# A change to a kernel

A Trainium2 kernel in Tile. Each change is traced through the code before it is run; then its result is given, and at the end why.

## The inputs

From the reference program:

~~~python
D_MODEL = 1024
BATCH = 1
SEQ = 256
DEPTH = 2
GRID_W = 64
CTX_LEN = 256
ROPE_BASE = 10000.0
ROPE_DIM = 64
ROPE_FREQS = ROPE_DIM // 4
NORM_EPS = 1e-6
MASK_VALUE = -1e30
DIFF_HEADS = 4
DIFF_DIM = 64
DIFF_VDIM = 2 * DIFF_DIM
DIFF_QBLOCK = 128
HGRN_HEADS = 4
HGRN_DK = 128
HGRN_DV = 128
HGRN_CHUNK = 64
SWA_Q_HEADS = 8
SWA_KV_HEADS = 2
SWA_GROUP = SWA_Q_HEADS // SWA_KV_HEADS
SWA_DIM = 64
WINDOW = 128
SWA_BLOCK = 128
BRANCH_WIDTH = 512
N_BRANCHES = 3
D_FF = 4 * D_MODEL
SPLIT_SIZES = (DIFF_HEADS * 2 * DIFF_DIM, DIFF_HEADS * 2 * DIFF_DIM, DIFF_HEADS * DIFF_VDIM,
               HGRN_HEADS * HGRN_DK, HGRN_HEADS * HGRN_DK, HGRN_HEADS * HGRN_DK,
               HGRN_HEADS * HGRN_DV, HGRN_HEADS * HGRN_DV,
               SWA_Q_HEADS * SWA_DIM, SWA_KV_HEADS * SWA_DIM, SWA_KV_HEADS * SWA_DIM,
               N_BRANCHES * D_MODEL)
IN_WIDTH = sum(SPLIT_SIZES)
F32 = jnp.float32
kernel_name = "hybrid_diffattn_hgrn2_swa_dit"
def setup_inputs(seed: int = 0) -> dict:
    key = jax.random.key(seed)
    ks = jax.random.split(key, 17)
    def nrm(k, shape, scale):
        return jax.random.normal(k, shape, F32) * scale
    return {
        "x": nrm(ks[0], (BATCH, SEQ, D_MODEL), 1.0),
        "c": nrm(ks[1], (BATCH, D_MODEL), 1.0),
        "ctx": nrm(ks[2], (BATCH, CTX_LEN, D_MODEL), 1.0),
        "c_ctx": nrm(ks[3], (D_MODEL,), 1.0),
        "w_ada": nrm(ks[4], (DEPTH, D_MODEL, 6 * D_MODEL), 0.5 * D_MODEL ** -0.5),
        "b_ada": nrm(ks[5], (DEPTH, 6 * D_MODEL), 0.01),
        "norm_g": 1.0 + nrm(ks[6], (DEPTH, 4, D_MODEL), 0.02),
        "w_in": nrm(ks[7], (DEPTH, D_MODEL, IN_WIDTH), D_MODEL ** -0.5),
        "diff_lambda": nrm(ks[8], (DEPTH, 4, DIFF_DIM), 0.1),
        "diff_subln": 1.0 + nrm(ks[9], (DEPTH, DIFF_VDIM), 0.02),
        "hgrn_lb": nrm(ks[10], (DEPTH, 2, HGRN_HEADS * HGRN_DK), 0.1),
        "hgrn_norm": 1.0 + nrm(ks[11], (DEPTH, HGRN_DV), 0.02),
        "swa_sink": nrm(ks[12], (DEPTH, SWA_Q_HEADS), 0.5),
        "w_branch": nrm(ks[13], (DEPTH, N_BRANCHES, BRANCH_WIDTH, D_MODEL), BRANCH_WIDTH ** -0.5),
        "w_out": nrm(ks[14], (DEPTH, D_MODEL, D_MODEL), D_MODEL ** -0.5),
        "w_mlp_up": nrm(ks[15], (DEPTH, D_MODEL, D_FF), D_MODEL ** -0.5),
        "w_mlp_down": nrm(ks[16], (DEPTH, D_FF, D_MODEL), D_FF ** -0.5),
    }
def setup_inputs(seed=0):
    import zlib
    import numpy as np
    out = dict(_drawn_inputs(seed))
    spreads = {}
    factors = {'norm_g': 3.203,
     'diff_lambda': 4.901,
     'diff_subln': 8.0,
     'hgrn_lb': 8.0,
     'hgrn_norm': 8.0,
     'swa_sink': 8.0}
    for name, (base, spread) in spreads.items():
        noise = np.random.default_rng([zlib.crc32(name.encode()), seed]).standard_normal(out[name].shape)
        drawn = base * np.exp(spread * noise) if base else spread * noise
        out[name] = __import__('jax').numpy.asarray(drawn.astype(out[name].dtype))
    for name, factor in factors.items():
        out[name] = (out[name] * factor).astype(out[name].dtype)
    return out
~~~

## The kernel

This version passes the check below. Parts that the changes do not touch are left out, as marked.

~~~python
import math
from contextlib import ExitStack, nullcontext
import numpy as np
import concourse.bass as bass
import concourse.tile as tile
from concourse import mybir
from concourse._compat import with_exitstack
F32 = mybir.dt.float32
F32R = mybir.dt.float32r
I32 = mybir.dt.int32
AF = mybir.ActivationFunctionType
ALU = mybir.AluOpType
AX = mybir.AxisListType
PSUM = bass.MemoryType.PSUM
D = 1024
T = 512
LAT = 256
DEPTH = 2
EPS = 1e-6
UNIT = 512
RAWS = 5
AHEAD = 100
O_DQ, O_DK, O_DV = 0, 512, 1024
O_HQ, O_HFF, O_HFB, O_HI, O_HG = 1536, 2048, 2560, 3072, 3584
O_SQ, O_SK, O_SV, O_GT = 4096, 4608, 4736, 4864
C_ID, C_RC, C_RS, C_BAND, C_I32, C_END = 0, 128, 384, 640, 896, 928
LEVELS = (1, 2, 4, 8, 16, 32, 64)
SMALL = 5
# ... lines 29 to 52 left out
    def __init__(self, t, base, units):
        self.t, self.base, self.n = t, base, units
        self.freed = [0] * units
        self.clock = 1
    def get(self, k=1):
        best = None
        for i in range(self.n - k + 1):
            w = self.freed[i:i + k]
            if any(f is None for f in w):
                continue
            s = (max(w), i)
            if best is None or s < best:
                best = s
        assert best is not None, "arena full"
        i = best[1]
        for u in range(i, i + k):
            self.freed[u] = None
        c = self.base + i * UNIT
        return Buf(self, i, k, self.t[:, c:c + k * UNIT])
class Buf:
    def __init__(self, arena, i, k, ap):
        self.a, self.i, self.k, self.ap = arena, i, k, ap
    def __getitem__(self, s):
        return self.ap[s]
    def free(self):
        a = self.a
        for u in range(self.i, self.i + self.k):
            assert a.freed[u] is None
            a.freed[u] = a.clock
        a.clock += 1
def r32(ap):
    return ap.bitcast(F32R)
def view(ap, off, dims):
    return bass.AP(ap.tensor, ap.offset + off, [list(ap.ap[0])] + [list(d) for d in dims])
def dram(ap, off, dims):
    return bass.AP(ap.tensor, ap.offset + off, [list(d) for d in dims])
class Net:
    def __init__(self, ctx, tc, ins, out):
# ... lines 91 to 93 left out
        cp = ctx.enter_context(tc.tile_pool(name="cp", bufs=1))
        pp = ctx.enter_context(tc.tile_pool(name="pp", bufs=1, space=PSUM))
        def const(n, cols, dt=F32):
            return cp.tile([128, cols], dt, tag=n, name=n)
# ... lines 98 to 101 left out
        self.bT = const("bT", 96)
        self.M = [const(f"M{l}", 96) for l in range(DEPTH)]
        self.CA = const("CA", 256)
        self.sb = const("sb", 128)
# ... lines 106 to 114 left out
        self.sm_i = 0
        self.raw = const("raw", RAWS * 1024)
        self.whl = const("whl", 2 * 4096)
        self.h = const("h", 2 * 8 * T)
# ... lines 119 to 121 left out
        self.A = Arena(self.arf, 0, nf)
        self.R = Arena(self.arr, 0, nr)
        self.x = {}
        self.last_dma = None
        self.fence = [0, 0, []]
        self.exps = []
        self.pumps = []
        self.rate = 1
        self.ps = [pp.tile([128, 512], F32, tag=f"b{i}", name=f"b{i}") for i in range(8)]
        self.nd, self.np = 2, 7
        self.di = self.mi = self.wi = self.ri = 0
        self.ident = self.cst[:, C_ID:C_ID + 128]
        self.hact = [(r32(self.h[:, k * T:(k + 1) * T]), r32(self.h[:, (8 + k) * T:(9 + k) * T]))
                     for k in range(8)]
    def hp(self):
        return self.tc.high_priority(offset=AHEAD)
    def dps(self):
        self.di += 1
        return self.ps[self.di % self.nd]
    def mps(self):
        self.mi += 1
        return self.ps[self.nd + self.mi % (self.np - self.nd)]
    def sm(self, n=1):
        if self.sm_i + n > 512:
            self.sm_i = 0
        r = self.sm_t[:, self.sm_i:self.sm_i + n]
        self.sm_i += n
        return r
    def raw_slot(self):
        c = (self.ri % RAWS) * 1024
        self.ri += 1
        return self.raw[:, c:c + 1024]
    def set_fence(self, ops, skip, count):
        self.fence = [skip, count, ops]
    def behind(self, ops, fn):
        with ExitStack() as st:
            for f in ops:
                st.enter_context(self.tc.issue_after(f.ins))
            return fn()
    def weights(self, pieces, rope=0, dst=None):
        nc, tc = self.nc, self.tc
        if dst is None:
            self.wi += 1
            c = (self.wi % 2) * 4096
            dst = self.whl[:, c:c + 4096]
        hi, lo = dst[:, 0:2048], dst[:, 2048:4096]
        skip, count, ops = self.fence
        if skip > 0 or count == 0:
            ops = []
        if skip > 0:
            self.fence[0] -= 1
        elif count > 0:
            self.fence[1] -= 1
        with self.hp():
            for half in range(2):
                raw = self.raw_slot()
                for to, src in pieces(half):
                    with tc.issue_after(self.last_dma.ins) if self.wi <= 1 else nullcontext():
                        self.last_dma = nc.sync.dma_start(to(raw), src)
                o = half * 1024
                for i in range(2):
                    if o < rope:
                        src = view(raw, 16 * i, [(32, 32), (1, 16)])
                        h, l = (view(t, o + 32 * i, [(64, 16), (1, 32)]) for t in (hi, lo))
                    else:
                        src = raw[:, i * 512:i * 512 + 512]
                        h, l = (t[:, o + i * 512:o + i * 512 + 512] for t in (hi, lo))
                    self.behind(ops, lambda: nc.scalar.copy(r32(h), src))
                    self.split_op = self.behind(ops, lambda: nc.vector.tensor_tensor(out=r32(l), in0=src, in1=h,
                                                                                     op=ALU.subtract))
        self.pump(self.rate)
        return r32(hi), r32(lo)
    def wblock(self, w, r0, nk, c0, cols, rope=False, dst=None):
        src = w[r0:r0 + nk * 128, c0:c0 + cols].rearrange("(k p) c -> p k c", p=128)
        nh = nk // 2
        pieces = lambda h: [(lambda r: r.rearrange("p (k c) -> p k c", k=nh), src[:, h * nh:h * nh + nh])]
        return self.w3(self.weights(pieces, rope=2048 if rope else 0, dst=dst), nk)
    def w3(self, blk, nk):
        return tuple(t.rearrange("p (k c) -> p k c", k=nk) for t in blk)
    def mm_cm(self, ps, w, nk, cc, act, t0, n, kt0=0, start=True, stop=True):
        nc = self.nc
        hi, lo = w
        for k in range(nk):
            xh, xl = act[kt0 + k]
            wh, wl = hi[:, k, cc:cc + 128], lo[:, k, cc:cc + 128]
            nc.tensor.matmul(ps, wh, xh[:, t0:t0 + n], start=start and k == 0, stop=False)
            nc.tensor.matmul(ps, wh, xl[:, t0:t0 + n], start=False, stop=False)
            nc.tensor.matmul(ps, wl, xh[:, t0:t0 + n], start=False, stop=stop and k == nk - 1)
    def mm_tm(self, ps, w, nk, c0, n, act, tt, kt0=0, start=True, stop=True):
        nc = self.nc
        hi, lo = w
        for k in range(nk):
            xh, xl = act[kt0 + k]
            xh, xl = xh[:, tt * 128:tt * 128 + 128], xl[:, tt * 128:tt * 128 + 128]
            wh, wl = hi[:, k, c0:c0 + n], lo[:, k, c0:c0 + n]
            nc.tensor.matmul(ps, xh, wh, start=start and k == 0, stop=False)
            nc.tensor.matmul(ps, xh, wl, start=False, stop=False)
            nc.tensor.matmul(ps, xl, wh, start=False, stop=stop and k == nk - 1)
    def setup(self):
        nc, A, I = self.nc, self.A, self.I
        ra, rb = A.get(1), A.get(1)
        xin = I["x"].rearrange("b (t p) d -> p (b t) d", p=128)
        cin = I["ctx"].rearrange("b (t p) d -> p (b t) d", p=128)
        self.xsrc = [cin[:, 0, :], cin[:, 1, :], xin[:, 0, :], xin[:, 1, :]]
        self.load_x(range(1))
        nc.sync.dma_start(self.cst[:, 0:128], I["cst"][:, 0:128])
        self.load_x(range(1, 4))
        nc.sync.dma_start(ra[64:72, 0:128], I["c"].rearrange("b (k p) -> (b k) p", p=128))
        nc.sync.dma_start(ra[72:80, 0:128], I["c_ctx"].rearrange("(k p) -> k p", p=128))
        nc.sync.dma_start(ra[0:64, 0:128], I["norm_g"].rearrange("l i (k p) -> (l i k) p", p=128))
        nc.sync.dma_start(ra[80:96, 0:128], I["hgrn_lb"].rearrange("l r (k p) -> (l r k) p", p=128))
        nc.sync.dma_start(rb[0:96, 0:128], I["b_ada"].rearrange("l (k p) -> (l k) p", p=128))
        nc.vector.memset(self.nhalf, -0.5)
        nc.vector.memset(self.ones, 1.0)
        nc.vector.memset(self.yss, EPS)
        nc.vector.memset(self.CA, 0.0)
        ps = self.mps()
        nc.tensor.transpose(ps[:, 0:96], ra[0:96, 0:128], self.ident[0:96, 0:96])
        nc.vector.tensor_copy(self.prm, ps[:, 0:96])
        ps = self.mps()
        nc.tensor.transpose(ps[:, 0:96], rb[0:96, 0:128], self.ident[0:96, 0:96])
        nc.vector.tensor_copy(self.bT, ps[:, 0:96])
        cc = self.prm[:, 64:80]
        sg = self.sm(16)
        nc.scalar.activation(sg, cc, AF.Sigmoid)
        ca = self.CA.rearrange("p (k m) -> p m k", m=32)
        nc.vector.tensor_tensor(out=ca[:, 0:2, :], in0=cc.rearrange("p (s k) -> p s k", s=2),
                                in1=sg.rearrange("p (s k) -> p s k", s=2), op=ALU.mult)
        for b in (ra, rb):
            b.free()
    def setup_mixers(self):
        nc, A, I = self.nc, self.A, self.I
        with self.tc.issue_after(self.last_dma.ins):
            nc.sync.dma_start(self.msk, I["msk"])
            nc.sync.dma_start(self.cst[:, 128:C_END], I["cst"][:, 128:C_END])
            lv = A.get(1)
            for l in range(DEPTH):
                nc.sync.dma_start(self.sl[:, l * 128:l * 128 + 128], dram(I["diff_subln"], l * 128, [(0, 128), (1, 128)]))
                nc.sync.dma_start(self.hn[:, l * 128:l * 128 + 128], dram(I["hgrn_norm"], l * 128, [(0, 128), (1, 128)]))
                nc.sync.dma_start(self.snk[:, l * 8:l * 8 + 8], dram(I["swa_sink"], l * 8, [(0, 128), (1, 8)]))
                nc.sync.dma_start(lv[:, l * 256:l * 256 + 256], dram(I["diff_lambda"], l * 256, [(0, 128), (1, 256)]))
        nc.vector.tensor_copy(r32(self.half[:, 0:128]), self.ident)
        nc.vector.tensor_copy(r32(self.half[:, 128:384]), self.cst[:, C_BAND:C_BAND + 256])
        pr = A.get(1)
        lv4 = lv[:, :].rearrange("p (a b d) -> p a b d", a=4, b=2)
        pr3 = pr[:, 0:256].rearrange("p (a d) -> p a d", a=4)
        nc.vector.tensor_tensor(out=pr3, in0=lv4[:, :, 0, :], in1=lv4[:, :, 1, :], op=ALU.mult)
        dot, e4 = self.sm(4), self.sm(4)
        nc.vector.tensor_reduce(out=dot, in_=pr3, axis=AX.X, op=ALU.add)
        nc.scalar.activation(e4, dot, AF.Exp)
        for l in range(DEPTH):
            li = 0.8 - 0.6 * math.exp(-0.3 * l)
            nc.vector.tensor_tensor(out=self.lam[:, l:l + 1], in0=e4[:, 2 * l:2 * l + 1], in1=e4[:, 2 * l + 1:2 * l + 2],
                                    op=ALU.subtract)
            nc.vector.tensor_scalar(out=self.lam[:, l:l + 1], in0=self.lam[:, l:l + 1], scalar1=li, scalar2=None,
                                    op0=ALU.add)
            nc.vector.tensor_scalar(out=self.sl[:, l * 128:l * 128 + 128], in0=self.sl[:, l * 128:l * 128 + 128],
                                    scalar1=1.0 - li, scalar2=None, op0=ALU.mult)
        nc.vector.tensor_scalar(out=self.snk[:, 16:32], in0=self.snk[:, 0:16], scalar1=-1.0, scalar2=None, op0=ALU.mult)
        l0, l1 = self.prm[:, 80:88], self.prm[:, 88:96]
        mx, e2, sm, rc = self.sm(8), self.sm(16), self.sm(8), self.sm(8)
        nc.vector.tensor_tensor(out=mx, in0=l0, in1=l1, op=ALU.max)
        nc.vector.tensor_tensor(out=e2[:, 0:8], in0=l0, in1=mx, op=ALU.subtract)
        nc.vector.tensor_tensor(out=e2[:, 8:16], in0=l1, in1=mx, op=ALU.subtract)
        nc.scalar.activation(e2, e2, AF.Exp)
        nc.vector.tensor_tensor(out=sm, in0=e2[:, 0:8], in1=e2[:, 8:16], op=ALU.add)
        nc.vector.reciprocal(rc, sm)
        nc.vector.tensor_tensor(out=e2[:, 0:8], in0=e2[:, 0:8], in1=rc, op=ALU.mult)
        nc.vector.tensor_tensor(out=e2[:, 8:16], in0=e2[:, 8:16], in1=rc, op=ALU.mult)
        nc.vector.tensor_tensor(out=e2[:, 8:16], in0=e2[:, 8:16], in1=e2[:, 0:8], op=ALU.add)
        nc.vector.tensor_tensor(out=e2[:, 8:16], in0=e2[:, 8:16], in1=e2[:, 0:8], op=ALU.subtract)
        nc.vector.tensor_scalar(out=self.oml, in0=e2[:, 8:16], scalar1=-1.0, scalar2=1.0, op0=ALU.mult, op1=ALU.add)
        for b in (lv, pr):
            b.free()
    def load_x(self, tts=range(4)):
        for t in tts:
            self.x[t] = self.A.get(2)
            self.last_dma = self.nc.sync.dma_start(self.x[t][:, :], self.xsrc[t])
    def pump(self, n=1):
        for _ in range(n):
            if self.pumps:
                self.pumps.pop(0)()
    def ada_queue(self, l, g):
        for half in range(2):
            for k in range(8):
                self.pumps.append(lambda half=half, k=k: self.ada_step(l, g, half, k))
        self.pumps.append(lambda: self.ada_done(l, g))
    def ada_step(self, l, g, half, k):
        nc = self.nc
        ca = self.CA.rearrange("p (k m) -> p k m", m=32)
        raw = self.ada_load(l, g, half, k)
        for j in range(4):
            nc.tensor.matmul(self.ps[7][32 * j:32 * j + 32, half * 256:half * 256 + 256], ca[:, k, :],
                             raw[:, j * 256:(j + 1) * 256], start=k == 0, stop=k == 7)
        raw.free()
    def ada_late(self, l, groups, ahead=2):
        todo = [(g, half, k) for g in groups for half in range(2) for k in range(8)]
        raws, acc = [], []
        def step(n):
            while len(raws) < min(n + 1 + ahead, len(todo)):
                raws.append(self.ada_load(l, *todo[len(raws)]))
            g, half, k = todo[n]
            self.ada_acc(raws[n], k, acc)
            if k == 7:
                self.ada_sum(l, g, half, acc)
                acc.clear()
        self.pumps += [lambda n=n: step(n) for n in range(len(todo))]
    def ada_load(self, l, g, half, k):
        src = self.I["w_ada"][l][k * 128:k * 128 + 128, g * 2048:(g + 1) * 2048]
        src = src.rearrange("p (j h c) -> p j h c", j=4, h=2)[:, :, half, :]
        raw = self.A.get(2)
        with self.tc.issue_after(self.last_dma.ins):
            self.nc.sync.dma_start(raw[:, :].rearrange("p (j c) -> p j c", j=4), src)
        return raw
    def ada_acc(self, raw, k, acc):
        ca = self.CA.rearrange("p (k m) -> p k m", m=32)
        if k == 0:
            acc += [self.A.get(2) for _ in range(2)]
        for s, a in enumerate(acc):
            with self.tc.issue_after(self.split_op.ins):
                if k == 0:
                    self.nc.vector.tensor_scalar(out=a[:, :], in0=raw[:, :], scalar1=ca[:, k, s:s + 1], scalar2=None,
                                                 op0=ALU.mult)
                else:
                    self.nc.vector.scalar_tensor_tensor(out=a[:, :], in0=raw[:, :], scalar=ca[:, k, s:s + 1],
                                                        in1=a[:, :], op0=ALU.mult, op1=ALU.add)
        raw.free()
    def ada_sum(self, l, g, half, acc):
        nc = self.nc
        ps = self.mps()
        for s, a in enumerate(acc):
            for j in range(4):
                nc.tensor.matmul(ps[32 * j:32 * j + 32, s * 256:s * 256 + 256], self.ones[:, 0:32],
                                 a[:, j * 256:j * 256 + 256], start=True, stop=True)
            a.free()
        t = self.A.get(1)
        nc.vector.tensor_copy(t[:, :], ps)
        p2 = self.mps()
        for c in range(4):
            nc.tensor.transpose(p2[:, c * 128:c * 128 + 128], t[:, c * 128:c * 128 + 128], self.ident)
        t.free()
        qs = slice(2 * half, 2 * half + 2)
        out = self.M[l].rearrange("p (s g j q) -> p s g j q", s=2, g=3, j=4)[:, :, g, :, qs]
        bb = self.bT[:, l * 48 + g * 16:l * 48 + g * 16 + 16].rearrange("p (j q) -> p j q", j=4)[:, :, qs]
        for s in range(2):
            nc.vector.tensor_tensor(out=out[:, s], in0=view(p2, s * 256, [(32, 4), (128, 2)]), in1=bb, op=ALU.add)
    def ada_done(self, l, g, qs=range(4), p2=None):
        nc = self.nc
        t = self.A.get(1)
        q0, nq = qs[0], len(qs)
        c = slice(q0 * 128, (q0 + nq) * 128)
        nc.vector.tensor_copy(t[:, c], self.ps[7][:, c])
        if p2 is None:
            p2 = self.mps()
        for q in qs:
            nc.tensor.transpose(p2[:, q * 128:q * 128 + 128], t[:, q * 128:q * 128 + 128], self.ident)
        t.free()
        out = self.M[l].rearrange("p (s g j q) -> p s g j q", s=2, g=3, j=4)[:, :, g]
        bb = self.bT[:, l * 48 + g * 16:l * 48 + g * 16 + 16].rearrange("p (j q) -> p j q", j=4)
        for s in range(2):
            src = view(p2, q0 * 128 + s, [(32, 4), (128, nq)])
            nc.vector.tensor_tensor(out=out[:, s, :, q0:q0 + nq], in0=src, in1=bb[:, :, q0:q0 + nq], op=ALU.add)
    def mvec(self, l, s, i):
        return self.M[l][:, s * 48 + i * 8:s * 48 + i * 8 + 8]
    def rstd(self, ms, cols, add=True):
        r = self.sm(cols)
        if add:
            self.nc.vector.tensor_scalar(out=ms, in0=ms, scalar1=EPS, scalar2=None, op0=ALU.add)
        self.nc.gpsimd.tensor_tensor(out=r, in0=ms, in1=self.nhalf[:, 0:cols], op=ALU.pow)
        return r
    def scale_vecs(self, l, sub, q=None):
        nc = self.nc
        part = lambda t: t if q is None else t.rearrange("p (a q) -> p a q", a=2)[:, :, q]
        res = []
        for s in range(2):
            S = self.sb[:, ((l * 2 + sub) * 2 + s) * 8:][:, 0:8]
            g = self.prm[:, l * 32 + sub * 16:l * 32 + sub * 16 + 8]
            nc.vector.scalar_tensor_tensor(out=part(S), in0=part(self.mvec(l, s, 3 * sub + 1)), scalar=1.0, in1=part(g),
                                           op0=ALU.add, op1=ALU.mult)
            res.append((S, self.mvec(l, s, 3 * sub)))
        return res
    def first_norm(self):
        nc = self.nc
        xT = [self.A.get(1) for _ in range(8)]
        for tt in range(4):
            x = self.x[tt]
            ss, xn = self.sm(1), self.A.get(2)
            nc.scalar.activation(xn[:, :], x[:, :], AF.Square, scale=D ** -0.5, accum_out=ss)
            r = self.rstd(ss, 1)
            nc.vector.tensor_scalar(out=xn[:, :], in0=x[:, :], scalar1=r, scalar2=None, op0=ALU.mult)
            for b in range(2):
                ps = self.mps()
                for q in range(4):
                    k = b * 4 + q
                    nc.tensor.transpose(ps[:, q * 128:q * 128 + 128], xn[:, k * 128:k * 128 + 128], self.ident)
                for q in range(4):
                    c = slice(tt * 128, tt * 128 + 128)
                    if q % 2 == 0:
                        nc.scalar.copy(xT[b * 4 + q][:, c], ps[:, q * 128:q * 128 + 128])
                    else:
                        nc.vector.tensor_copy(xT[b * 4 + q][:, c], ps[:, q * 128:q * 128 + 128])
            xn.free()
            x.free()
        return xT
    def first_mod(self, xT, sv, q):
        nc = self.nc
        for k in (q, 4 + q):
            hi, lo = self.hact[k]
            for s in range(2):
                S, B = sv[s]
                x = xT[k][:, (1 - s) * LAT:(2 - s) * LAT]
                if k % 2 and s:
                    nc.scalar.activation(x, x, AF.Identity, bias=B[:, k:k + 1], scale=S[:, k:k + 1])
                else:
                    nc.vector.tensor_scalar(out=x, in0=x, scalar1=S[:, k:k + 1], scalar2=B[:, k:k + 1],
                                            op0=ALU.mult, op1=ALU.add)
            nc.scalar.copy(hi, xT[k][:, :])
            e = nc.vector if k % 2 else nc.gpsimd
            e.tensor_tensor(out=lo, in0=xT[k][:, :], in1=hi.bitcast(F32), op=ALU.subtract)
            xT[k].free()
    def first_blocks(self, offs, evacs):
        nc, tc = self.nc, self.tc
        w = self.I["w_in"][0]
        wa = self.I["w_ada"][0]
        ca = self.CA.rearrange("p (k m) -> p k m", m=32)
        n = len(offs)
        third = self.R.get(8)
        dst = [self.whl[:, 0:4096], self.whl[:, 4096:8192], third.ap]
        xT = self.first_norm()
        def load(out, src):
            with tc.issue_after(self.last_dma.ins):
                self.last_dma = nc.sync.dma_start(out, src)
        for q in range(4):
            qc = slice(q * 128, q * 128 + 128)
            for k in range(8):
                raw = self.A.get(1)
                load(raw[:, :].rearrange("p (j c) -> p j c", j=4),
                     wa[k * 128:k * 128 + 128, 0:2048].rearrange("p (j c) -> p j c", j=4)[:, :, qc])
                for j in range(4):
                    nc.tensor.matmul(self.ps[7][32 * j:32 * j + 32, qc], ca[:, k, :], raw[:, j * 128:(j + 1) * 128],
                                     start=k == 0, stop=k == 7)
                raw.free()
            with self.hp():
                self.ada_done(0, 0, (q,), self.ps[6])
                self.first_mod(xT, self.scale_vecs(0, 0, q), q)
            for i, off in enumerate(offs):
                c = (q * n + i) % (2 * RAWS) * 512
                raw = self.raw[:, c:c + 512].rearrange("p (a c) -> p a c", a=2)
                load(raw, w[:, off:off + 256].rearrange("(a q p) c -> p a q c", a=2, q=4)[:, :, q])
                hi, lo = (dst[i][:, o:o + 2048].rearrange("p (a q c) -> p a q c", a=2, q=4)[:, :, q] for o in (0, 2048))
                nc.scalar.copy(r32(hi), raw)
                nc.vector.tensor_tensor(out=r32(lo), in0=raw, in1=hi, op=ALU.subtract)
        for q in range(4):
            for i in range(n):
                hi, lo = self.w3((r32(dst[i][:, 0:2048]), r32(dst[i][:, 2048:4096])), 8)
                for u in range(2):
                    ps = self.ps[i * 2 + u]
                    for k in (q, 4 + q):
                        self.mm_cm(ps, (hi[:, k:k + 1], lo[:, k:k + 1]), 1, u * 128, [self.hact[k]], 0, T,
                                   start=k == 0, stop=k == 7)
                    if q == 3:
                        evacs[i](u, ps)
        third.free()
    def prenorm(self, tt, yb):
        nc = self.nc
        x = self.x[tt]
        ss = self.sm(2)
        for b in range(2):
            c = slice(b * 512, b * 512 + 512)
            nc.scalar.activation(yb[:, c], x[:, c], AF.Square, scale=D ** -0.5, accum_out=ss[:, b:b + 1])
        s1 = self.sm(1)
        nc.vector.tensor_scalar(out=s1, in0=ss[:, 0:1], scalar1=ss[:, 1:2], scalar2=EPS, op0=ALU.add, op1=ALU.add)
        r = self.rstd(s1, 1, False)
        for b in range(2):
            c = slice(b * 512, b * 512 + 512)
            if b == 0:
                nc.vector.tensor_scalar(out=yb[:, c], in0=x[:, c], scalar1=r, scalar2=None, op0=ALU.mult)
            else:
                nc.scalar.activation(yb[:, c], x[:, c], AF.Copy, scale=r)
        tiles = []
        for b in range(2):
            ps = self.mps()
            for q in range(4):
                k = b * 4 + q
                nc.tensor.transpose(ps[:, q * 128:q * 128 + 128], yb[:, k * 128:k * 128 + 128], self.ident)
            tiles.append(ps)
        return tiles
    def modulate(self, tt, sv, tiles, yb, ops=(), quick=False):
        nc = self.nc
        S, B = sv[1 if tt < 2 else 0]
        res = []
        for b, ps in enumerate(tiles):
            for q in range(4):
                k = b * 4 + q
                o = yb[:, k * 128:k * 128 + 128]
                i = ps[:, q * 128:q * 128 + 128]
                if (b == 1 if quick else q == 3):
                    nc.scalar.activation(o, i, AF.Identity, bias=B[:, k:k + 1], scale=S[:, k:k + 1])
                else:
                    self.behind(ops, lambda: nc.vector.tensor_scalar(out=o, in0=i, scalar1=S[:, k:k + 1],
                                                                     scalar2=B[:, k:k + 1], op0=ALU.mult, op1=ALU.add))
            src = yb[:, b * 512:b * 512 + 512].rearrange("p (k t) -> p k t", k=4)
            hi = view(self.h, b * 4 * T + tt * 128, [(T, 4), (1, 128)])
            lo = view(self.h, (8 + b * 4) * T + tt * 128, [(T, 4), (1, 128)])
            res.append((nc.vector.tensor_copy if quick and not b else nc.scalar.copy)(r32(hi), src))
            e = nc.vector if b or quick else nc.gpsimd
            res.append(e.tensor_tensor(out=r32(lo), in0=src, in1=hi, op=ALU.subtract))
        yb.free()
        return res
    def gate_rows(self, l, sub, s):
        nc = self.nc
        gm = self.sm(8)
        g = self.prm[:, l * 32 + sub * 16 + 8:l * 32 + sub * 16 + 16]
        nc.vector.tensor_tensor(out=gm, in0=self.mvec(l, s, 3 * sub + 2), in1=g, op=ALU.mult)
        G = self.A.get(2)
        for b in range(2):
            ps = self.mps()
            for q in range(4):
                k = b * 4 + q
                nc.tensor.transpose(ps[:, q * 128:q * 128 + 128], gm[:, k:k + 1].broadcast_to([128, 128]), self.ident)
            nc.scalar.copy(G[:, b * 512:b * 512 + 512], ps)
        return G
    def post(self, tt, y, yss):
        nc = self.nc
        x = self.x[tt]
        ms = self.sm(1)
        nc.vector.tensor_reduce(out=ms, in_=yss, axis=AX.X, op=ALU.add)
        r = self.rstd(ms, 1, False)
        for b in range(2):
            c = slice(b * 512, b * 512 + 512)
            op = nc.vector.scalar_tensor_tensor(out=x[:, c], in0=y[:, c], scalar=r, in1=x[:, c], op0=ALU.mult, op1=ALU.add)
            yield op
    def tm_out(self, w, r0, act, y, yss, seqs, add, gains=None, after=None):
        nc = self.nc
        junk = self.A.get(1)
        left = {tt: 2 for tt in y}
        def finish(tt, b, ps):
            o = y[tt][:, b * 512:b * 512 + 512]
            with self.hp():
                src = ps
                if add:
                    nc.vector.tensor_tensor(out=o, in0=src, in1=o, op=ALU.add)
                    src = o
                elif not gains:
                    nc.scalar.copy(o, src)
                if gains:
                    nc.scalar.activation(junk[:, :], src, AF.Square, scale=D ** -0.5, accum_out=yss[tt][:, b:b + 1])
                    nc.vector.tensor_tensor(out=o, in0=src, in1=gains(tt)[:, b * 512:b * 512 + 512], op=ALU.mult)
            left[tt] -= 1
        for tts, halves, whole in seqs:
            for b in halves:
                ps = {}
                order = [(kh, tt) for kh in range(2) for tt in tts]
                blks = {}
                if whole:
                    order = [(kh, tt) for tt in tts for kh in range(2)]
                    blks = {kh: self.wblock(w, r0 + kh * 512, 4, b * 512, 512) for kh in range(2)}
                for kh, tt in order:
                    if kh not in blks:
                        blks[kh] = self.wblock(w, r0 + kh * 512, 4, b * 512, 512)
                    if not kh:
                        ps[tt] = self.dps()
                    self.mm_tm(ps[tt], blks[kh], 4, 0, 512, act, tt, kt0=kh * 4, start=not kh, stop=kh == 1)
                    if kh:
                        finish(tt, b, ps[tt])
            for tt in tts:
                if gains and left[tt] == 0:
                    after(tt)
        junk.free()
    def hgrn_dense(self, l, w, hp):
        nc, A = self.nc, self.A
        q0 = 0 if l == 0 else LAT
        st = [dict(KX=A.get(2)) for _ in range(2)]
        def gate(b, i, ps, t0, n):
            hd = hp * 2 + i
            k = st[i]["KX"][:, b * T + t0:b * T + t0 + n]
            with self.hp():
                nc.scalar.activation(k, ps, AF.Sigmoid, scale=-1.0)
            if l > 0:
                o = self.oml[:, b * 4 + hd:b * 4 + hd + 1]
                nc.gpsimd.tensor_scalar(out=k, in0=k, scalar1=o, scalar2=None, op0=ALU.mult)
        def query(b, i, ps, t0, n):
            q = st[i]["q"] = A.get(1)
            sg = A.get(1)
            with self.hp():
                nc.scalar.activation(sg[:, t0:T], ps, AF.Sigmoid)
                nc.vector.tensor_tensor(out=q[:, t0:T], in0=ps, in1=sg[:, t0:T], op=ALU.mult)
            sg.free()
        load = lambda off: (lambda: self.wblock(w, 0, 8, off + hp * 256, 256))
        if l == 0 and hp == 0:
            self.first_blocks((O_HFF, O_HFB, O_HQ), [lambda i, ps: gate(0, i, ps, 0, T), lambda i, ps: gate(1, i, ps, 0, T),
                                                     lambda i, ps: query(0, i, ps, 0, T)])
            self.setup_mixers()
        else:
            skew = l > 0 and hp == 0
            also = None
            if skew:
# ... lines 619 to 642 left out
    def pair_bufs(self, tts):
        tts = list(tts)
        bufs = [self.A.get(1) for _ in range(len(tts) // 2)]
        return bufs, {tt: bufs[n // 2][:, (n % 2) * 256:(n % 2) * 256 + 256] for n, tt in enumerate(tts)}
    def tm_pair(self, w, off, dst=None):
        bufs, v = self.pair_bufs(range(4))
        blk = []
        def fill(tts):
            if not blk:
                blk.append(self.wblock(w, 0, 8, off, 256, dst=dst))
            for tt in tts:
                ps = self.dps()
                self.mm_tm(ps[:, 0:256], blk[0], 8, 0, 256, self.hact, tt)
                with self.hp():
                    self.nc.scalar.copy(v[tt], ps[:, 0:256])
        return bufs, v, fill
    def hgrn_head(self, l, hd, s, v, gn, ys):
        nc, A = self.nc, self.A
# ... lines 661 to 670 left out
        ps = self.mps()
        nt = len(tiles)
        for n, tt in enumerate(tiles):
            for j in range(4):
# ... lines 675 to 683 left out
        TB, TC = A.get(1), A.get(1)
# ... lines 685 to 736 left out
        ps = self.mps()
# ... lines 738 to 750 left out
        ps = self.mps()
# ... lines 752 to 760 left out
        ps = self.mps()
        vc = slice(hd % 2 * 128, hd % 2 * 128 + 128)
        for tt in tiles:
# ... lines 764 to 768 left out
            for n, (a, st) in enumerate(src):
                nc.tensor.matmul(o, a, v[st][:, vc], start=n == 0, stop=n == len(src) - 1)
        for b in (Am, Ao, Ax):
            b.free()
        yield
        yield from self.readout(ps, tiles, lambda tt: gn[tt][:, vc], ys[hd])
    def readout(self, ps, tiles, gain, ys):
        nc, A = self.nc, self.A
        q0 = tiles[0] * 128
        nt = len(tiles)
        sq = A.get(1)
        nc.scalar.activation(sq[:, q0:T], ps[:, q0:T], AF.Square, scale=128 ** -0.5)
# ... lines 781 to 795 left out
    def split(self, ys, ps, q0):
        nc = self.nc
        hi, lo = ys
        nc.scalar.copy(hi[:, q0:T], ps[:, q0:T])
        nc.vector.tensor_tensor(out=lo[:, q0:T], in0=ps[:, q0:T], in1=hi[:, q0:T].bitcast(F32), op=ALU.subtract)
    def acts(self, n):
        b = self.R.get(2 * n)
        return [b], [(r32(b[:, 2 * i * T:(2 * i + 1) * T]), r32(b[:, (2 * i + 1) * T:(2 * i + 2) * T])) for i in range(n)]
    def exp(self, out, in_, **kw):
        self.exps = self.exps[-3:] + [self.nc.scalar.activation(out, in_, AF.Exp, **kw)]
    def rope(self, t):
        nc, A = self.nc, self.A
        x = t[:, LAT:T]
        b = A.get(1)
        for q in range(4):
            o, i = slice(q * 32, q * 32 + 32), slice((q ^ 1) * 32, (q ^ 1) * 32 + 32)
            nc.gpsimd.tensor_tensor(out=b[o, 0:LAT], in0=x[i], in1=self.cst[i, C_RS:C_RS + LAT], op=ALU.mult)
        nc.gpsimd.tensor_tensor(out=x, in0=x, in1=self.cst[:, C_RC:C_RC + LAT], op=ALU.mult)
        nc.gpsimd.tensor_tensor(out=x, in0=x, in1=b[:, 0:LAT], op=ALU.add)
        b.free()
    def stack_q(self, t, c, t0):
        nc = self.nc
        own, oth = slice(64 * c, 64 * c + 64), slice(64 - 64 * c, 128 - 64 * c)
        S = self.R.get(1)
        nc.vector.tensor_copy(r32(S[own, t0:T]), t[own, t0:T])
        nc.vector.tensor_tensor(out=r32(S[oth, t0:T]), in0=t[own, t0:T], in1=S[own, t0:T], op=ALU.subtract)
        return S
    def stack_k(self, t):
        nc = self.nc
        K1 = [self.R.get(1) for _ in range(2)]
        KL = [self.R.get(1) for _ in range(2)]
        for c in range(2):
            own, oth = slice(64 * c, 64 * c + 64), slice(64 - 64 * c, 128 - 64 * c)
            nc.scalar.copy(r32(K1[c][own, :]), t[own, :])
            nc.scalar.copy(r32(K1[c][oth, :]), t[own, :])
            for o in (own, oth):
                nc.vector.tensor_tensor(out=r32(KL[c][o, :]), in0=t[own, :], in1=K1[c][own, :], op=ALU.subtract)
        return K1, KL
    def scores(self, ps, S, c, tt, K1, KL, nk, stop=True):
        nc = self.nc
        q = slice(tt * 128, tt * 128 + 128)
        nc.tensor.matmul(ps[:, 0:nk], r32(S[:, q]), r32(K1[c][:, 0:nk]), start=True, stop=False)
        nc.tensor.matmul(ps[:, 0:nk], r32(S[:, q]), r32(KL[c][:, 0:nk]), start=False, stop=stop)
    def diff_dense(self, l, w, hp):
        nc, A = self.nc, self.A
# ... lines 841 to 855 left out
    def diff_head(self, l, hd, q, k, v, ys):
        nc, A = self.nc, self.A
# ... lines 858 to 861 left out
        S = [self.stack_q(q, c, q0) for c in range(2)]
# ... lines 863 to 866 left out
        W = {}
        for tt in tiles:
            nk = 256 if tt < 2 else 512
            P = [A.get(1), A.get(1)]
# ... lines 871 to 895 left out
        ps = self.mps()
# ... lines 897 to 904 left out
    def swa_dense(self, l, w):
        nc, A = self.nc, self.A
# ... lines 907 to 917 left out
        ps = self.mps()
# ... lines 919 to 922 left out
        Q = []
        for b in range(2):
            def pieces(h):
                for i in range(2):
                    for kv in range(2):
                        c0 = O_SQ + kv * 256 + (b * 2 + i) * 64
                        src = w[h * 512:h * 512 + 512, c0:c0 + 64].rearrange("(k p) c -> p k c", p=128)
                        o = i * 128 + kv * 64
                        yield lambda r: r.rearrange("p (k c) -> p k c", k=4)[:, :, o:o + 64], src
# ... lines 932 to 940 left out
    def swa_stacks(self, l, Q, kT):
        q0 = 0 if l == 0 else LAT
        self.rope(kT)
        K1, KL = self.stack_k(kT)
        kT.free()
        S = {}
        for g in range(4):
            self.rope(Q[g])
            for kv in range(2):
                S[g, kv] = self.stack_q(Q[g], kv, q0)
            Q[g].free()
        return S, K1, KL
    def swa_unit(self, l, tt, gp, S, K1, KL, v, ys):
        nc, A = self.nc, self.A
# ... lines 955 to 958 left out
        P = [bufs[i // per][:, i % per * nk:i % per * nk + nk] for i in range(4)]
# ... lines 960 to 985 left out
        PT = []
# ... lines 987 to 999 left out
        ps = self.mps()
# ... lines 1001 to 1013 left out
    def gates(self, l, j, bufs=()):
        nc, A = self.nc, self.A
# ... lines 1016 to 1018 left out
        for b in range(4):
            blk = self.wblock(self.I["w_in"][l], 0, 8, O_GT + j * D + b * 256, 256)
            for i in range(2):
                ps = self.dps()
                self.mm_cm(ps[:, 0:n], blk, 8, i * 128, self.hact, q0, n)
                g = bufs[b * 2 + i] if b * 2 + i < len(bufs) else A.get(1)
                with self.hp():
                    if j == 1:
# ... lines 1027 to 1042 left out
                def pieces(h):
                    for kv in range(2):
                        src = wb[kv * 256 + h * 128:kv * 256 + h * 128 + 128, cols].rearrange("(g d) c -> d g c", d=64)
                        yield lambda r: r[64 * kv:64 * kv + 64].rearrange("p (k c) -> p k c", k=2), src
# ... lines 1047 to 1068 left out
    def cm_blocks(self, loads, q0, skew, evac, done=lambda b: None, also=None):
        segs = [(q0, T - q0)]
        b0 = 0
        if skew and q0 == 0:
            blks = [loads[b]() for b in range(2)]
            for t0 in (0, LAT):
# ... lines 1075 to 1083 left out
            b0 = 2
        for b in range(b0, len(loads)):
            blk = loads[b]()
            for i in range(2):
# ... lines 1088 to 1091 left out
    def run(self, *gens):
        gens = list(gens)
        while gens:
            for g in list(gens):
                try:
                    next(g)
                except StopIteration:
                    gens.remove(g)
    def pipeline(self, gens, depth):
        gens, live = list(gens), []
        while gens or live:
            if gens and len(live) < depth:
                live.append(gens.pop(0))
            for g in list(live):
                try:
                    next(g)
                except StopIteration:
                    live.remove(g)
    def layer(self, l):
        nc, A, I = self.nc, self.A, self.I
        last = l == DEPTH - 1
        self.nd = 3 if last else 2
        w = I["w_in"][l]
# ... lines 1115 to 1152 left out
        G = {s: self.gate_rows(l, 0, s) for s in ((1, 0) if not last else (0,))}
# ... lines 1154 to 1161 left out
        def after(tt):
            with self.hp():
                ops = list(self.post(tt, y[tt], yss[tt]))
                if not last:
                    self.modulate(tt, sv, self.prenorm(tt, y[tt]), y[tt])
                    return
                late.append((tt, sv, self.prenorm(tt, y[tt]), y[tt]))
                if tt == 3:
                    res = self.modulate(*late[0], ops=ops) + self.modulate(*late[1], quick=True)
                    self.set_fence(res, 1, 2)
# ... lines 1172 to 1211 left out
        for qd in range(4):
            ab, act, wb = {}, {}, {}
            def wu(b):
                if not last and qd in (0, 3):
                    self.rate = 2 if (qd, b) >= (0, 2) else 0
                if qd == 0 and b < nb:
                    wb[b] = self.R.get(8)
                return self.wblock(I["w_mlp_up"][l], 0, 8, qd * 1024 + b * 256, 256, dst=wb[b].ap if b in wb else None)
            def done(b):
                if b in wb:
                    wb[b].free()
            self.cm_blocks([lambda b=b: wu(b) for b in range(4)], q0, qd == 0,
                           lambda b, i, ps, t0, nn: relu2(ab, act, b * 2 + i, ps, t0, nn), done)
            if qd == 3:
                G = {s: self.gate_rows(l, 1, s) for s in ((1, 0) if not last else (0,))}
                if not last:
                    sv = self.scale_vecs(l + 1, 0)
            if last and qd == 3:
                seqs = [((2, 3), (0,), False), ((2, 3), (1,), True)]
            elif qd == 3:
# ... lines 1232 to 1239 left out
    def build(self):
        self.setup()
        for g in (1, 2):
            self.ada_queue(0, g)
        for l in range(DEPTH):
            self.layer(l)
@with_exitstack
def hybrid_kernel(ctx: ExitStack, tc: tile.TileContext, ins, out):
    Net(ctx, tc, ins, out).build()
_INS = ['x', 'c', 'ctx', 'c_ctx', 'w_ada', 'b_ada', 'norm_g', 'w_in', 'diff_lambda', 'diff_subln', 'hgrn_lb',
        'hgrn_norm', 'swa_sink', 'w_branch', 'w_out', 'w_mlp_up', 'w_mlp_down']
def kernel(**inputs):
# ... lines 1252 to 1258 left out
    for name, a in vals.items():
        arrays[f"in_{name}_dram"] = a
        ins[name] = nc.dram_tensor(f"in_{name}_dram", a.shape, mybir.dt.from_np(a.dtype), kind="ExternalInput").ap()
    out = nc.dram_tensor("out_0_dram", (1, LAT, D), F32, kind="ExternalOutput").ap()
# ... lines 1263 to 1267 left out
~~~

## The check

Each version is built for the chip and then run in the instruction-level simulator with its race detector on. The run must end, and the outputs must be finite and agree with the reference within bounds. A version can fail by a data race, a semaphore race, a deadlock, NaN or inf, wrong values, a read of memory that it has not written, or a refusal by the build. The simulator fills memory that was never written with NaN and refuses most reads of bytes that still belong to an earlier tile. Tile gives a tile its slot at its first write; tiles of one tag take their slots in the order in which the code first writes them, while other ready work may be reordered; a deadlock over slots is found when the kernel is built. The race detector takes semaphore waits and drains, with what follows from them, as order. Queue order serves between TensorE's matmuls and transposes, except in the row-tile case below; on another engine it does not order a compute instruction's write after an earlier compute instruction's read, whatever the distance. It also counts as data races, when nothing orders them, two engines on one PSUM bank and 32-partition quadrant, reads included; two matmuls from different row tiles of one tiling mode into one bank and quadrant; and two Pool instructions in which different Q7 cores both read or both write the same 16 partitions, the cores being counted from each operand's start partition. A wait on an engine's compute instruction covers its earlier compute instructions. Most reads of SBUF or PSUM bytes last written under another tensor's name are refused, padding included.

## Change 1, to the kernel above

~~~diff
--- before.py
+++ after.py
@@ -321,7 +321,7 @@
             while len(raws) < min(n + 1 + ahead, len(todo)):
                 raws.append(self.ada_load(l, *todo[len(raws)]))
             g, half, k = todo[n]
-            self.ada_acc(raws[n], k, acc)
+            self.ada_acc(raws[n], k, acc, 1 if l == DEPTH - 1 and g else 2)
             if k == 7:
                 self.ada_sum(l, g, half, acc)
                 acc.clear()
@@ -333,10 +333,10 @@
         with self.tc.issue_after(self.last_dma.ins):
             self.nc.sync.dma_start(raw[:, :].rearrange("p (j c) -> p j c", j=4), src)
         return raw
-    def ada_acc(self, raw, k, acc):
+    def ada_acc(self, raw, k, acc, streams):
         ca = self.CA.rearrange("p (k m) -> p k m", m=32)
         if k == 0:
-            acc += [self.A.get(2) for _ in range(2)]
+            acc += [self.A.get(2) for _ in range(streams)]
         for s, a in enumerate(acc):
             with self.tc.issue_after(self.split_op.ins):
                 if k == 0:
@@ -355,15 +355,16 @@
                                  a[:, j * 256:j * 256 + 256], start=True, stop=True)
             a.free()
         t = self.A.get(1)
-        nc.vector.tensor_copy(t[:, :], ps)
+        n = 2 * len(acc)
+        nc.vector.tensor_copy(t[:, 0:n * 128], ps[:, 0:n * 128])
         p2 = self.mps()
-        for c in range(4):
+        for c in range(n):
             nc.tensor.transpose(p2[:, c * 128:c * 128 + 128], t[:, c * 128:c * 128 + 128], self.ident)
         t.free()
         qs = slice(2 * half, 2 * half + 2)
         out = self.M[l].rearrange("p (s g j q) -> p s g j q", s=2, g=3, j=4)[:, :, g, :, qs]
         bb = self.bT[:, l * 48 + g * 16:l * 48 + g * 16 + 16].rearrange("p (j q) -> p j q", j=4)[:, :, qs]
-        for s in range(2):
+        for s in range(len(acc)):
             nc.vector.tensor_tensor(out=out[:, s], in0=view(p2, s * 256, [(32, 4), (128, 2)]), in1=bb, op=ALU.add)
     def ada_done(self, l, g, qs=range(4), p2=None):
         nc = self.nc
@@ -393,7 +394,7 @@
         nc = self.nc
         part = lambda t: t if q is None else t.rearrange("p (a q) -> p a q", a=2)[:, :, q]
         res = []
-        for s in range(2):
+        for s in range(1 if sub and l == DEPTH - 1 else 2):
             S = self.sb[:, ((l * 2 + sub) * 2 + s) * 8:][:, 0:8]
             g = self.prm[:, l * 32 + sub * 16:l * 32 + sub * 16 + 8]
             nc.vector.scalar_tensor_tensor(out=part(S), in0=part(self.mvec(l, s, 3 * sub + 1)), scalar=1.0, in1=part(g),
~~~

### Trace

1. The diff, hunk by hunk.
 - `ada_late.step`: passes a stream count to `ada_acc`, which is 1 for l = 1 with g of 1 or 2, and 2 otherwise.
 - `ada_acc`: the accumulators taken at k == 0 number `streams`, each 2 arena units (1024 fp32 columns).
 - `ada_sum`: `n = 2 * len(acc)`. The PSUM evacuation, the transposes and the final adds into `self.M[l]` are cut to the streams present. Banks come from `mps()`, two per call as before.
 - `scale_vecs`: for l = 1, sub = 1 only s = 0 is made, so the returned list has one entry and `self.sb` columns 56:64 are not written.

2. Signature and callers. `ada_acc` now needs four arguments. The printed call is `self.ada_acc(raws[n], k, acc, 1 if l == DEPTH - 1 and g else 2)`. Python parses this as `(1 if (l == 1 and g) else 2)`. For g = 0 the `and` gives 0, so 2 streams. For l = 1, g = 1 or 2 it gives 1 stream. For l = 0 it gives 2. No other call of `ada_acc` is printed, and its only natural home is `step`.

3. `ada_acc` by hand. Assume groups 0, 1, 2 for l = 1 (the call of `ada_late` is in left-out lines of `layer`).
 - n = 0: (g, half, k) = (0, 0, 0), and acc gets two buffers. k = 1..7 accumulate into both. At k = 7 `ada_sum` runs and `acc.clear()` follows.
 - n = 16: (1, 0, 0), and acc gets one buffer. `for s, a in enumerate(acc)` runs s = 0 only. The k == 0 branch writes all of `a[:, :]` with `tensor_scalar`, so no NaN is left in it. k = 1..7 add with scalar `ca[:, k, 0:1]`.
 - n = 47: (2, 1, 7), the last add, then the sum.
 The list is empty at each k == 0 because the clear runs at each k == 7, so a stale two-entry list cannot cross from group 0 into group 1. `raw.free()` stands after the loop and runs once per step either way.

4. Which stream is s = 0? In `setup`, `ca[:, 0:2, :]` receives `cc.rearrange("p (s k) -> p s k", s=2)`. Rows 64:72 of `ra` are `c` and rows 72:80 are `c_ctx`. So s = 0 is `c`, the latent stream, and s = 1 is the context. `modulate` agrees: `S, B = sv[1 if tt < 2 else 0]`, with tiles 0 and 1 from `ctx`. The kept stream is the latent one.

5. `ada_sum` with one accumulator. The matmuls write `ps[32j:32j+32, 0:256]` for j = 0..3, all with `start=True, stop=True`. Columns 256:512 of that bank get nothing. Are they read? `n = 2`, so the copy takes `ps[:, 0:256]` into `t[:, 0:256]`, and all four quadrants of those columns were written. The loop `for c in range(n)` transposes columns 0:128 and 128:256 of `t` into `p2[:, 0:256]`, and columns 256:512 of `t` are untouched and unread. The add uses `view(p2, 0, [(32, 4), (128, 2)])`, whose largest offset is 3·32 + 128 = 224, inside 0:256. With two accumulators n = 4, and all widths are 512 as before. `a.free()` does not shorten `acc`, so both `len(acc)` reads see 1. The local `n` shadows nothing in this method.

6. Legality and PSUM order. The copy is VectorE, one PSUM input, fp32, output in SBUF. The transposes are fp32 128×128. The ones-matmuls have K = 128 and M = 32, so they differ only in column tile, not row tile. `first_mm` clears written bits over the bank in the quadrants written. Each 32-row output owns its quadrant, and with one stream there is a single group per quadrant. Is a later user of this bank hurt by the missing writes? The printed matmul groups that take an `mps()` bank begin with their own start flag, and a start clears the whole bank for the quadrant, so no bit state is inherited by them.

7. What stays unwritten in `M[1]`. Layout is s·48 + g·16 + j·4 + q, and `mvec(l, s, i)` is columns s·48 + i·8 to +8. Group 0 covers i = 0, 1, group 1 covers i = 2, 3, and group 2 covers i = 4, 5. Unwritten now are columns 64:96, which is s = 1, i = 2..5. `M` is a `const` tile with no printed fill, so any read there returns NaN or is refused.

8. The readers of those columns.
 - `scale_vecs(1, 0)` loops both streams and reads i = 1 and i = 0. For s = 1 that is columns 56:64 and 48:56, both group 0, still made for both streams. The condition `sub and l == DEPTH - 1` is falsy for sub = 0, so both entries exist when `if not last: sv = self.scale_vecs(l + 1, 0)` feeds the context tiles.
 - `scale_vecs(1, 1)` now loops s = 0 only and reads columns 32:40 and 24:32, which are written.
 - `gate_rows(1, 0, s)` reads i = 2 and `gate_rows(1, 1, s)` reads i = 5. Both calls use `((1, 0) if not last else (0,))`, so s = 0 only in layer 1.
 Every printed reader stays out of 64:96. The precedence `1 if sub and l == DEPTH - 1 else 2` matches the intended case, and layer 0 with sub = 1 still gets 2.

9. Is `sv[1]` ever taken from the one-entry list? That needs `modulate` with tt < 2 in layer 1, sub 1. In `after`, the last layer appends to `late` and on `tt == 3` uses `late[0]` and `late[1]`. The sequences of that layer are partly left out. With tiles 0 and 1 in them, `late[0]` and `late[1]` would be those tiles and 2 and 3 would never be modulated. The printed MLP sequence for last is `(2, 3)`, and q0 is LAT there in `hgrn_dense` and `swa_stacks`. So `late` holds tiles 2 and 3, and `sv[0]` is taken.

10. Arena placement. In groups 1 and 2 one `get(2)` fewer is live, so total occupancy falls. Placement follows `(max(w), i)`, so later buffers land on other units than before. Could that fragment the arena until `assert best is not None` fires? The sizes `nf` and `nr` are in left-out lines, so it cannot be replayed. Two units are released throughout the accumulation, which pushes against it, though a strict guarantee does not follow.

11. Order on moved units. All units are slices of one tile, and Tile tracks overlapping accesses and emits the waits, so a different unit carries its own dependency. The `issue_after(self.split_op.ins)` edges still point from an earlier instruction to a later one, so removing the second stream's instructions removes edges and closes no cycle. The pump count is still 48 steps, so `raws` prefetch and `self.rate` are unchanged.

12. Weighing. The removed work is the context stream's modulation for layer 1 after its first group. The riskiest access is the modulation table read in layer 1 beside columns 64:96, and it is closed by `for s in range(1 if sub and l == DEPTH - 1 else 2)` together with the `(0,)` branches of `gate_rows`. Values for the latent stream come from the same operations as before. What remains open is arena fragmentation and an unseen reader in `layer`, neither supported by a printed line. The forecast is a pass.

Verdict before the run: it passes the check (chance of passing: 90 in 100).

### Result

The version passed the check. It also gave the right result on a Trainium2 chip.

## Why change 1 passed

A near version read memory that it had not written, or went out of bounds:

~~~text
RuntimeError: Attempt to read data for sbuf tensor M1_67 (id: 12) accessed memory that's uninitialized
~~~

From that version to this one:

~~~diff
--- before.py
+++ after.py
@@ -395,5 +395,5 @@
         part = lambda t: t if q is None else t.rearrange("p (a q) -> p a q", a=2)[:, :, q]
         res = []
-        for s in range(2):
+        for s in range(1 if sub and l == DEPTH - 1 else 2):
             S = self.sb[:, ((l * 2 + sub) * 2 + s) * 8:][:, 0:8]
             g = self.prm[:, l * 32 + sub * 16:l * 32 + sub * 16 + 8]
~~~

Layer 1 no longer builds the context stream's modulation for groups 1 and 2. `1 if l == DEPTH - 1 and g else 2` makes one accumulator there, and `for s in range(len(acc))` then fills only s = 0. With the layout s·48 + g·16 + j·4 + q, columns 64:96 of `self.M[1]` are never written.

The easiest break is a reader that still loops over both streams. `scale_vecs(1, 1)` with s = 1 would read `self.mvec(l, s, 3 * sub + 1)`, which is i = 4, columns 80:88, and these are unwritten. The line `for s in range(1 if sub and l == DEPTH - 1 else 2)` keeps it to s = 0, columns 32:40.

The near version has `for s in range(2)` at that place and differs nowhere else. Its message names `M1_67` as uninitialized, which is the modulation tile of layer 1. It does not name the instruction; the read of columns 80:88 by `scalar_tensor_tensor` is the likely one, since this line is the only difference.

The other printed readers stay clear. `scale_vecs(1, 0)` reads only group 0, which is still made for both streams, and `gate_rows` runs in the last layer with `(0,)`. The rule that decides is the simulator's refusal of unwritten bytes, given by the message; which bytes are unwritten comes from the code.

The trace in hindsight. The forecast was right. Step 8 decided it, resting on the column count of step 7: it listed each printed reader of `self.M[1]` and kept them all out of 64:96. Step 3 assumed the group list of `ada_late`, and step 11 reused it for its 48 pumps. Step 9 inferred the tiles in `late` from partly left-out sequences. Step 10 could not replay the arena because its sizes are left out. The passing run settles the doubts of step 12 for this build: the arena did not run full and no unseen reader touched unwritten columns. The chip run also gave the right result.

To carry over. When a change stops producing part of a table for one layer, compute the columns left unwritten and check every reader's index range for that layer, including helpers that loop over all streams though only one result is used later.
